# A change to a kernel

A Trainium2 kernel in raw Bass. Each change is traced through the code before it is run; then its result is given, and at the end why.

## The inputs

From the reference program:

~~~python
D_MODEL = 1024
BATCH = 1
SEQ = 1024
DEPTH = 2
CTX_LEN = 256
GRID_W = 64
HEAD_DIM = 64
A_Q_HEADS = 8
A_KV_HEADS = 2
A_GROUP = A_Q_HEADS // A_KV_HEADS
WINDOW = 128
ATTN_BLOCK = 128
ROPE_BASE = 10000.0
GLA_HEADS = 4
GLA_DK = 64
GLA_DV = 128
GLA_RANK = 16
GLA_TAU = 16.0
GLA_CHUNK = 64
A_Q_W = A_Q_HEADS * HEAD_DIM
A_KV_W = A_KV_HEADS * HEAD_DIM
GLA_K_W = GLA_HEADS * GLA_DK
GLA_V_W = GLA_HEADS * GLA_DV
EVEN_SPLITS = (A_Q_W, A_KV_W, A_KV_W, GLA_K_W, GLA_K_W, GLA_V_W, GLA_V_W, 2 * GLA_RANK)
EVEN_IN = sum(EVEN_SPLITS)
MIX_W = A_Q_W + GLA_V_W
CONV_W = 3
N_GROUPS = 4
EXPERTS_PER_GROUP = 8
N_EXPERTS = N_GROUPS * EXPERTS_PER_GROUP
TOP_K = 2
D_EXPERT = 512
MOE_BLOCK = 128
N_EVEN = (DEPTH + 1) // 2
N_ODD = DEPTH // 2
DEEPNORM_ALPHA = (2.0 * DEPTH) ** 0.25
DEEPNORM_BETA = (8.0 * DEPTH) ** -0.25
LN_EPS = 1e-5
RMS_EPS = 1e-6
kernel_name = 'hybrid_dit_swa_gla_shortconv_hmoe'
_drawn_inputs = setup_inputs
def setup_inputs(seed: int = 0) -> dict:
    key = jax.random.key(seed)
    ks = jax.random.split(key, 25)
    D = D_MODEL
    def nrm(k, shape, s):
        return jax.random.normal(k, shape, jnp.float32) * s
    return {
        'x': nrm(ks[0], (BATCH, SEQ, D), 1.0),
        'c': nrm(ks[1], (BATCH, D), 1.0),
        'ctx': nrm(ks[2], (BATCH, CTX_LEN, D), 1.0),
        'c_ctx': nrm(ks[3], (D,), 1.0),
        'w_in_even': nrm(ks[4], (N_EVEN, D, EVEN_IN), D ** -0.5),
        'w_out_even': nrm(ks[5], (N_EVEN, MIX_W, D), MIX_W ** -0.5 * DEEPNORM_BETA),
        'attn_sink': nrm(ks[6], (N_EVEN, A_Q_HEADS), 1.0),
        'gla_wa2': nrm(ks[7], (N_EVEN, 2, GLA_RANK, GLA_K_W), GLA_RANK ** -0.5),
        'gla_ba': nrm(ks[8], (N_EVEN, 2, GLA_K_W), 0.1),
        'gla_norm_w': 1.0 + nrm(ks[9], (N_EVEN, GLA_V_W), 0.02),
        'w_in_odd': nrm(ks[10], (N_ODD, D, 3 * D), D ** -0.5),
        'conv_w': nrm(ks[11], (N_ODD, CONV_W, D), CONV_W ** -0.5),
        'conv_b': nrm(ks[12], (N_ODD, D), 0.02),
        'w_out_odd': nrm(ks[13], (N_ODD, D, D), D ** -0.5 * DEEPNORM_BETA),
        'ada_w': nrm(ks[14], (DEPTH, D, 6 * D), 0.5 * D ** -0.5),
        'ada_b': nrm(ks[15], (DEPTH, 6 * D), 0.02),
        'ln_w': 1.0 + nrm(ks[16], (DEPTH, 2, D), 0.02),
        'ln_b': nrm(ks[17], (DEPTH, 2, D), 0.02),
        'router_wg': nrm(ks[18], (DEPTH, D, N_GROUPS), D ** -0.5),
        'router_bg': nrm(ks[19], (DEPTH, N_GROUPS), 0.01),
        'router_we': nrm(ks[20], (DEPTH, D, N_EXPERTS), D ** -0.5),
        'router_be': nrm(ks[21], (DEPTH, N_EXPERTS), 0.01),
        'moe_w1': nrm(ks[22], (DEPTH, N_EXPERTS, D, D_EXPERT), D ** -0.5),
        'moe_w3': nrm(ks[23], (DEPTH, N_EXPERTS, D, D_EXPERT), D ** -0.5),
        'moe_w2': nrm(ks[24], (DEPTH, N_EXPERTS, D_EXPERT, D), D_EXPERT ** -0.5 * DEEPNORM_BETA),
    }
def setup_inputs(seed=0):
    import zlib
    import numpy as np
    out = dict(_drawn_inputs(seed))
    spreads = {}
    factors = {'ctx': 7.578,
     'c_ctx': 4.34,
     'attn_sink': 64.0,
     'gla_wa2': 6.463,
     'gla_ba': 8.0,
     'gla_norm_w': 64.0,
     'conv_b': 21.867,
     'ada_b': 3.816,
     'router_bg': 58.212,
     'router_be': 56.04}
    for name, (base, spread) in spreads.items():
        noise = np.random.default_rng([zlib.crc32(name.encode()), seed]).standard_normal(out[name].shape)
        drawn = base * np.exp(spread * noise) if base else spread * noise
        out[name] = __import__('jax').numpy.asarray(drawn.astype(out[name].dtype))
    for name, factor in factors.items():
        out[name] = (out[name] * factor).astype(out[name].dtype)
    return out
~~~

## The kernel

This version passes the check below. Parts that the changes do not touch are left out, as marked.

~~~python
from contextlib import ExitStack
import numpy as np
import concourse.bass as bass
from concourse import mybir
D, SEQ, CTX, DEPTH = 1024, 1024, 256, 2
P = 128
NT, NTC = SEQ // P, (SEQ + CTX) // P
KC = D // P
EVEN_IN = 2336
Q0, K0, V0, GQ0, GK0, GV0, R0, G0 = 0, 512, 640, 768, 1024, 1280, 1792, 2304
HEADS, HD = 8, 64
GH, DV = 4, 128
NE, NG, DE = 32, 4, 512
CAPS = [64, 64, 288, 256, 256, 160] + [128] * 5 + [64] * 13 + [32] * 8
STEPS = [(0, 1), (16, 17), (10,), (7,), (15, 30, 31), (9,), (4,), (4,), (13, 26, 27), (6,), (8,), (18, 19), (3,), (3,),
         (20, 21), (14, 28, 29), (2,), (2,), (2, 11, 24), (22, 23), (5,), (5, 12, 25)]
NB = len(STEPS)
BASE, GROUPS, FIRST, LAST = [None] * NE, [], {}, {}
for _b, _places in enumerate(STEPS):
# ... lines 20 to 27 left out
    if len({w for _, _, w in _group}) > 1:
# ... lines 29 to 31 left out
for _b in range(NB + 1):
    _new = [q for q in STEPS[_b] if FIRST[q] == _b] if _b < NB else []
# ... lines 34 to 42 left out
for _n, _piece in enumerate(PIECES):
    _slot = _n
    if _n >= SLOTS:
        _, _, _slot, BEFORE[_n] = _held.pop(0)
# ... lines 47 to 56 left out
OVER, OVER_TURN = 24, 6
TABLE = NB + OVER + 4
# ... lines 59 to 117 left out
def program(nc, T, out):
# ... lines 119 to 122 left out
    with ctx:
        sems = {}
        def S(name):
            if name not in sems:
                sems[name] = ctx.enter_context(nc.semaphore(name))
            return sems[name]
        def sb(name, shape, dt=f32):
            return ctx.enter_context(nc.sbuf_tensor(name, shape, dt))
        def hold(eng):
            eng.sem_inc(S("held"), 1)
        class Steps:
            def __init__(self, eng, name):
                self.eng, self.sem, self.n = eng, S(name), 0
# ... lines 136 to 138 left out
            def wait(self):
                self.eng.wait_ge(self.sem, self.n)
# ... lines 141 to 144 left out
        gate = sb("gate", [P, 2, D])
# ... lines 146 to 180 left out
        nmin, rsum, rden = (col(6).rearrange("p (j g) -> p j g", j=3) for _ in range(3))
# ... lines 182 to 187 left out
        sd, rs, nm = (col(2) for _ in range(3))
# ... lines 189 to 196 left out
        ov = ints[:, 104:130]
# ... lines 198 to 244 left out
        w13_over = [at(bigA, 4096 * n, KC, 512) for n in range(2)]
        w2_over = at(bigA, 16384, DE // P, D)
# ... lines 247 to 255 left out
        pair = [at(bigA, o, 2, D) for o in (17408, 19456, 21504, 0, 2048, 4096, 6144, 8192)]
        row_at = [blocks[:, 12 + t, :] for t in range(4)] + [hh[:, t] for t in range(4, NT)]
        diag0 = lnwb[:, :].rearrange("p (j k n) -> p j k n", j=2, k=KC)
        diag1 = at(bigA, 10240, 2, KC, P)
        zt1 = [bigA[:, 12288 + D * j:12288 + D * (j + 1)] for j in range(2)]
        chosen = route[:, 0:256]
        logit = route[:, 256:544].rearrange("p (t n) -> p t n", t=NT)
        pick = route[:, 544:1056].rearrange("p (k t e) -> p k t e", k=2, t=NT)
        SEL = 6
        hits, rest_l = at(bigB, 9760, SEL, NE), at(bigB, 9760 + SEL * NE, SEL, NE)
        g_dif, g_exp = at(bigB, 8516, NT, NG), at(bigB, 8548, NT, NG)
        g_key, g_hot = at(bigB, 8580, SEL, NG), at(bigB, 8580 + SEL * NG, SEL, NG)
        gmax, kmax, pgrp, top1, top2, dlt, ex, w0 = (bigB[:, 8628 + 8 * n:8636 + 8 * n] for n in range(8))
        ahead = at(bigB, 4096, NT + 1, NE)
        rt = [at(bigB, 4608 + 256 * n, NT, NE) for n in range(4)]
        re32 = [bigB[:, 5632 + 32 * n:5664 + 32 * n] for n in range(7)]
        rows4 = bigB[0:NE, 5888:6016]
        spread = bigB[:, 6016:6112]
        col_e = [bigB[0:NE, 6112 + n:6113 + n] for n in range(10)]
        rov = at(bigB, 7168, OVER + 1, NE)
        lane_is = [at(bigB, 1024, NT, P), at(bigB, 3072, NT, P)]
        step_is = at(bigB, 7392, 16, TABLE)
        first_key, first_is = bigB[:, 6200:6216], at(bigB, 3072, NT, P)
        slot_f, lane_f, step_f = (at(bigB, 6144 + 16 * n, 16) for n in range(3))
        u1T = at(bigB, 0, KC, SEQ)
        zT = at(bigA, 4096, KC, SEQ)
        wc = [at(bigA, 12288 + 2560 * j, KC, 2 * P) for j in range(2)]
        wc_s1 = [at(bigA, 12288 + 2560 * j + 2048, 4, P) for j in range(2)]
        conv_in = at(bigA, 0, 2, SEQ + 2)
        part1, part2, part5 = normw[:, :], [at(bigA, 2304 + 512 * j, 512) for j in range(2)], at(bigA, 3328, 512)
        conv_y = cst[:, C_AT["cos"][0]:C_AT["cos"][0] + SEQ]
        SETS = [(cp, m) for cp in range(KC // 2) for m in (1, 2, 0)]
        SUM_BANK, SIDE_BANK, CROSS_BANK = (4, 0), (5, 1), (2, 3)
        u_sum2, u_sum3 = at(bigA, 17408, 4, 512), at(bigA, 19456, 4, 512)
        u_sum4 = [at(bigA, 23552, 2, 512), lowT[:, 0:8, :].rearrange("p (k h) i -> p k (h i)", k=2)]
        wout1 = at(bigB, 0, KC, D)
        block = ctx.enter_context(nc.Block())
        def state_at(s, c, q):
            return 2 * q + (c if s == 0 else 1 - c)
        PAIRS, SLOTS_ALL = 4 * NT, 4 * NT + 4
        def pair_at(p):
            n, r = p // 4, p % 4
            keys = [(k, t) for k, t in enumerate((n - 1, n, NT, NT + 1, n + 1)) if 0 <= t < NT or 2 <= k < 4]
            return n, r, keys, keys[0][0] * P, keys[-1][0] * P + P
        def gla_tiles(m):
            return (m, NT - 1 - m)
        ctx_tiles = [(NT, NT + 1), (NT + 1, NT)]
        def over_count(eng, l):
# ... lines 304 to 313 stand in the diff
        last_unit = {g: max(n for n, u in enumerate(units) if u[0] == g) for g in range(5)}
        sums_after = {8 + 3 * (i // 2) + i % 2: i for i in range(20)}
        gates_after, shared_from = 22, 24
        side_from = 26
        lots = {38: (0, 5), 42: (5, NTC)}
        lots_d = {41: (0, 5), 45: (5, NTC)}
        gate_order = [8, 9, 0, 7, 1, 6, 2, 5, 3, 4]
        def unit_cols(g, t):
            return groups[g] if t < NT else ctx_cols[g]
        def by_act(n):
            return n < shared_from or n % 2 == 0 and n <= last_unit[3]
        def evicted(n):
            return ("proj_a", sum(by_act(i) for i in range(n + 1))) if by_act(n) else \
                ("proj_d", sum(not by_act(i) for i in range(n + 1)))
        def unit_of(g, t):
            return units.index((g, t))
        n_act = sum(by_act(n) for n in range(len(units)))
        n_dve = len(units) - n_act
        def mod_of(l, sub, s=0):
            if l == 0 and sub == 0:
                return modc[:, 0, :, s], modc[:, 1, :, s]
            r = 6 * l + 3 * sub - 2
            return modx[:, r], modx[:, r + 1]
        def normed_mod(i):
            return lncol[:, i, 1], lncol[:, i, 0]
        def logits_at(t):
            return bank(5)[:, t * 36:(t + 1) * 36] if t < SEL else bank(4)[:, (t - SEL) * 36:(t - SEL + 1) * 36]
        def parts(ap):
            return [ap[:, k, :] for k in range(KC)]
        conv_order = [(s, n) for s in range(2) for n in (1, 2)]
        for _s in range(len(SETS)):
            conv_order += [(_s, n) for n in ((1, 2) if _s >= 2 else ()) + (6, 5, 7, 3, 4)]
        copy_order = [(s, n) for s, (_, m) in enumerate(SETS) for n in ((1, 2, 5) if m == 2 else (1, 2, 5, 4))]
        sum_order = [(s, n) for s, (_, m) in enumerate(SETS) for n in ((11, 22, 12, 21) if m == 2 else (11, 22, 12))]
        def conv_loaded(s):
            return S(f"w_in{s % 2}"), (48, 32)[s % 2] + 16 * (s // 2 + 1)
        def made(s, n):
            return S("conv_mm"), conv_order.index((s, n)) + 1
        def copied(s, n):
            return S("conv_a"), copy_order.index((s, n)) + 1
        def summed(s, n):
            return S("conv_d"), sum_order.index((s, n)) + 1
        def c21_done(s):
            return summed(s, 21) if SETS[s][1] == 2 else copied(s, 4)
        def conv_dst(s, row, half):
            cp, m = SETS[s]
            if m == 0:
                return zT[:, 2 * cp + row, 512 * half:512 * half + 512]
# ... lines 362 to 365 left out
        def _(sp):
            def load(dst, src, name, **how):
                sp.dma_start(dst, src, **how).then_inc(S(name), 16)
            def x_tile(t):
                if t >= 3:
                    sp.wait_ge(S("u_T"), t - 2)
                src = T["x"][0, t * P:(t + 1) * P, :] if t < NT else T["ctx"][0, (t - NT) * P:(t - NT + 1) * P, :]
                load(xring[t % 3], src, f"x_in{t % 3}")
            load(craw[:, 0, :], T["c"].rearrange("o (p k) -> (o p) k", k=KC), "cond_in")
            load(craw[:, 1, :], T["c_ctx"].rearrange("(p k) -> p k", k=KC), "cond_in")
            ada_k = [T["ada_w"][l].rearrange("(p k) n -> p k n", k=KC) for l in range(DEPTH)]
            for n in range(4):
                if n == 3:
                    x_tile(0)
                load(ada_first[:, 2 * n:2 * n + 2, :], ada_k[0][:, 2 * n:2 * n + 2, 0:2 * D], f"ada_in{n}")
                if n == 0:
                    load(cst[:, 0:C_FIRST], T["const_f"][:, 0:C_FIRST], "const_in")
                    for l in range(DEPTH):
                        load(biasc[:, l], T["ada_b"][l].rearrange("(m p k) -> p m k", m=6, k=KC), "bias_in")
            def w_in(g):
# ... lines 386 to 388 left out
                load(wring[:, g % 2, :, 0:w], T["w_in_even"][0].rearrange("(p k) n -> p k n", k=KC)[:, :, lo:lo + w],
                     f"w_in{g % 2}")
            def ada_part(n):
# ... lines 392 to 396 left out
                load(ada_ring[n % 4], ada_k[l][:, k:k + 2, m * D:(m + 1) * D], f"ada_in{n % 4}")
# ... lines 398 to 407 left out
            load(cst[:, C_FIRST:], T["const_f"][:, C_FIRST:], "const_in")
            sp.wait_ge(S("wa2_zero"), 1)
            load(wa2x[0:16, 0:256], T["gla_wa2"][0, 0], "wa2_in")
            load(wa2x[16:32, 256:512], T["gla_wa2"][0, 1], "wa2_in")
            load(wa2x[32:33, :], T["gla_ba"][0].rearrange("(o d) n -> o (d n)", o=1), "wa2_in")
            load(sink, T["attn_sink"][0:1, :].to_broadcast([P, HEADS]), "wa2_in")
            for m in range(3):
                load(convp[:, m, :], T["conv_w"][0, m].rearrange("(c p) -> p c", p=P), "wa2_in",
                     allow_slow_non_contiguous=True)
            load(convp[:, 3, :], T["conv_b"][0].rearrange("(c p) -> p c", p=P), "wa2_in",
                     allow_slow_non_contiguous=True)
            for i, name in enumerate(("ln_w", "ln_b")):
                load(lncol[:, 0:2, i], T[name][0].rearrange("j (p k) -> p j k", k=KC), "wa2_in")
                load(lncol[:, 2, i], T[name][1, 0].rearrange("(p k) -> p k", k=KC), "wa2_in")
# ... lines 422 to 429 left out
            load(normw[:, :], T["gla_norm_w"][0:1, :].to_broadcast([P, GH * DV]), "wa2_in")
            def ln_params(l, j):
                load(lnw, T["ln_w"][l, j:j + 1, :].to_broadcast([P, D]), "ln_in")
                load(lnb, T["ln_b"][l, j:j + 1, :].to_broadcast([P, D]), "ln_in")
            w_a = T["w_out_even"][0, 0:512].rearrange("(g r d) n -> g d r n", g=2, d=HD)
            for n, (t0, t1) in enumerate(WOUT_A):
                sp.wait_ge(S("g_o"), max(t0, t1) + 1)
                for g in range(2):
                    rows = slice(HD * g, HD * g + HD)
                    load(proj[rows, t0:t1 + 1:t1 - t0, 768:1792], w_a[g][:, 2 * n:2 * n + 2, :], "wout_in")
            sp.wait_ge(S("r_mm"), NT)
            load(wout_g, T["w_out_even"][0, 512:1024].rearrange("(p k) n -> p k n", k=4), "wout_g")
            sp.wait_ge(S("g_o"), NT)
            def router(l):
                load(wr[:, :, 0:NG], T["router_wg"][l].rearrange("(p k) n -> p k n", k=KC), "wr_in")
                load(wr[:, :, NG:], T["router_we"][l].rearrange("(p k) n -> p k n", k=KC), "wr_in")
                load(rbias[0:1, 0:NG], T["router_bg"][l:l + 1, :], "wr_in")
                load(rbias[0:1, NG:], T["router_be"][l:l + 1, :], "wr_in")
            def piece(l, n):
                m, h, q = PIECES[n]
                if n >= SLOTS:
                    m_was, h_was, q_was = BEFORE[n]
                    if m_was < 2:
                        sp.wait_ge(S(f"h_mm{l}"), 4 * LAST[q_was] + 2 * m_was + h_was + 1)
                    else:
                        sp.wait_ge(S(f"y_mm{l}"), LAST[q_was] + 1)
# ... lines 456 to 461 left out
                src = T[("moe_w1", "moe_w3", "moe_w2")[m]][l].rearrange("e (p h k) n -> p e h (k n)", p=P, h=2)[:, :, h]
                if q < 2:
                    src = src[:, q, :]
                else:
                    e = sp.value_load(order[0:1, q:q + 1], min_val=0, max_val=NE - 1)
                    src = src[:, bass.ds(e, 1), :].squeeze(1)
                slot = SLOT_OF[m, h, q][0]
                if slot >= 12:
                    dst = bigC[:, 2048 * (slot - 12):2048 * (slot - 11)]
                else:
                    b0, b1 = SLOT_BLOCKS[slot]
                    dst = bigA[:, D * b0:D * (b0 + 2)]
                    if b1 != b0 + 1:
                        dst, src = blocks[:, b0:b1 + 1:b1 - b0, :], src.rearrange("p (b n) -> p b n", b=2)
                load(dst, src, f"w_in_{slot}")
            for t in range(NT):
                if t >= 2:
                    sp.wait_ge(S("res"), t - 1)
                load(xin[:, t % 2], T["x"][0, t * P:(t + 1) * P, :], f"x_in{t % 2}")
                if t == 1:
                    sp.wait_ge(S("mix_T"), 1)
                    ln_params(0, 0)
                    router(0)
                    sp.wait_ge(S("mix_d"), NT)
                    piece(0, 0)
                if t == 3:
                    sp.wait_ge(S("mix_T"), 3)
                    piece(0, 1)
            for n in (2, 3):
                sp.wait_ge(S("mix_T"), NT + n - 3)
                piece(0, n)
            for l in range(DEPTH):
                def store(t):
                    sp.wait_ge(S("ln"), 2 * l * NT + t + 1)
                    sp.dma_start(h_dram[l][t * P:(t + 1) * P, :], hh[:, t]).then_inc(S("h_out"), 16)
                for t in range(NT - 1):
                    store(t)
                sp.wait_ge(S("nrm"), (2 * l + 1) * NT)
                for n in range(EARLY[l], 8):
                    piece(l, n)
                store(NT - 1)
                ln_params(l, 1)
                for n in range(8, len(PIECES)):
                    piece(l, n)
                    if n == WEIGHTS_OUT:
                        sp.wait_ge(S("routed"), 8 * l + 7)
                        sp.dma_start(w_dram[l], wts[:, :, :].rearrange("p k t -> p (k t)")).then_inc(S("h_out"), 16)
                    if n == WEIGHTS_IN:
                        sp.wait_ge(S("h_out"), 16 * (NT + 1) * (l + 1))
                        w_rows = w_dram[l].rearrange("(h i) (k t) -> i k h t", h=2, k=2)
                        for h in range(2):
                            load(row_w[:, h, :], w_rows[:, :, h, :], "wr_in")
                for n, slot in enumerate(ROW_SLOTS):
                    m, h, q = LAST_IN[slot]
                    sp.wait_ge(S(f"h_mm{l}"), 4 * LAST[q] + 2 * m + h + 1)
                    dst = blocks[:, 12 + 2 * n:14 + 2 * n, :] if n < 2 else hh[:, 2 * n:2 * n + 2]
# ... lines 518 to 539 stand in the diff
                def conv_weights(s):
                    cp, m = SETS[s]
                    load(wc[s % 2], w_odd[:, m, :, cp, :], f"w_in{s % 2}")
                sp.wait_ge(S(f"y_mm{l}"), NB)
                for t in range(NT):
                    rows = y_dram[l][t * 2 * P:(t + 1) * 2 * P, :].rearrange("(h p) n -> p h n", h=2)
                    if t == 0:
                        load(pair[0][:, :, 0:512], rows[:, :, 0:512], "w_in_0")
                        load(pair[0][:, :, 512:], rows[:, :, 512:], "w_in_8")
                    else:
                        load(pair[t], rows, f"w_in_{t}")
                if l == 0:
                    for s in range(2):
                        sp.wait_ge(S("comb"), 3 + s)
                        conv_weights(s)
                if l == DEPTH - 1:
                    for n, t in enumerate([*range(NT - 2), NT - 1, NT - 2]):
                        sp.wait_ge(S("ln"), (2 * l + 1) * NT + n + 1)
                        sp.dma_start(out[0, t * P:(t + 1) * P, :], hh[:, t]).then_inc(S("out_done"), 16)
                    sp.wait_ge(S("out_done"), 16 * NT)
                    return
                for s in range(2, len(SETS)):
                    sp.wait_ge(*made(s - 2, 4))
                    conv_weights(s)
                sp.wait_ge(S("ln"), 2 * NT)
                ln_params(1, 0)
                router(1)
                w_o = T["w_out_odd"][0].rearrange("(k p) n -> p k n", p=P)
                sp.wait_ge(*made(len(SETS) - 1, 2))
                load(wout1[:, :, 0:512], w_o[:, :, 0:512], "wout_in")
                sp.wait_ge(*made(len(SETS) - 1, 3))
                load(wout1[:, :, 512:], w_o[:, :, 512:], "wout_g")
                sp.wait_ge(S("z_ok"), KC)
                for n in range(EARLY[1]):
                    piece(1, n)
        @block.tensor
        def _(pe):
            mm, tp = nc.tensor.matmul, nc.tensor.transpose
            def transposes(src, b, n=KC):
                for k in range(n):
                    last = tp(bank(b + k // 4)[:, (k % 4) * P:(k % 4 + 1) * P], cols(src, n)[:, k, :], ident)
                return last
            def fill(b, n):
                for _ in range(n):
                    mm(bank(b), cc("ones"), cst[:, 0:512], start=True, stop=True, skip_group_check=True)
            pe.wait_ge(S("cond_ok"), 1)
            for k in range(KC):
                if k % 2 == 0:
                    pe.wait_ge(S(f"ada_in{k // 2}"), 16)
# ... lines 589 to 633 left out
            def gate_rows(n, diag, b):
                pe.wait_ge(S("diag"), n + 1)
                for h in range(2):
                    last = mm(bank(b + h), cc("ones"), diag[:, 4 * h:4 * h + 4, :], start=True, stop=True)
                last.then_inc(S("gate_rows"), 1)
            def side(t):
                if t == 0:
                    pe.wait_ge(S("gate_ev"), 2)
# ... lines 642 to 671 left out
            for n in range(len(units)):
# ... lines 673 to 675 left out
                if n == gates_after:
                    gate_rows(0, diag0[:, 0], 4)
                    gate_rows(1, diag0[:, 1], 6)
# ... lines 679 to 930 left out
            def moe(l):
# ... lines 932 to 958 left out
                def gathered_T(b, j, loads, at_=2):
                    pe.wait_ge(S(f"xg_in{l}_{j}"), 16 * loads)
                    transposes(xg[:, j], at_).then_inc(S(f"x_T{l}"), 1)
                def hidden_half(b, m):
# ... lines 963 to 967 left out
                    for h in range(2):
# ... lines 969 to 976 left out
                        last.then_inc(S(f"h_mm{l}"), 1)
# ... lines 978 to 982 left out
                def output(b):
# ... lines 984 to 998 left out
                    last.then_inc(S(f"y_mm{l}"), 1)
# ... lines 1000 to 1007 left out
                n_over = over_count(pe, l)
                for b in range(1, NB):
# ... lines 1010 to 1016 left out
                gated_T(NB - 1)
                output(NB - 1)
                def block_of(i, j):
# ... lines 1020 to 1022 left out
                    for m in range(2):
                        pe.wait_ge(S(f"w_over{l}_{m}"), 16 * (b + 1 - NB))
                        for k in range(KC):
                            last = mm(bank(m), xT[:, j, k, :], w13_over[m][:, k, :], start=(k == 0), stop=(k == KC - 1))
                        last.then_inc(S(f"h_mm{l}"), 2)
# ... lines 1028 to 1031 left out
                    pe.wait_ge(S(f"w_over{l}_2"), 16 * (b + 1 - NB))
                    for n in range(2):
                        for k in range(DE // P):
                            last = mm(bank(6 + n), gT[:, k, :], w2_over[:, k, n * 512:(n + 1) * 512], start=(k == 0),
                                      stop=(k == DE // P - 1))
                    last.then_inc(S(f"y_mm{l}"), 1)
                run_over(pe, n_over, block_of)
# ... lines 1039 to 1044 left out
                return wc[s % 2][:, 4 * half:4 * half + 4, row * P:(row + 1) * P]
            def conv_first(s):
                pe.wait_ge(*conv_loaded(s))
                if s >= 2:
                    pe.wait_ge(*c21_done(s - 2))
                product(s, SUM_BANK, quarter(s, 0, 0), lambda k: u1T[:, k, 0:512], True)
                if s >= 2:
                    pe.wait_ge(*summed(s - 2, 11))
                product(s, SIDE_BANK, quarter(s, 0, 1), lambda k: u1T[:, 4 + k, 0:512], True)
            def conv_rest(s):
                pe.wait_ge(S("u_sums"), 4)
                pe.wait_ge(*copied(s, 1))
                pe.wait_ge(S("w_sum"), 3 * s + 2)
                product(s, SUM_BANK, quarter(s, 0, 0), lambda k: u_sum2[:, k, :], False)
                if s >= 2:
                    pe.wait_ge(*summed(s - 2, 12))
                product(s, CROSS_BANK, wc_s1[s % 2], lambda k: u1T[:, k, 512:], True)
                pe.wait_ge(*copied(s, 2))
                product(s, SUM_BANK, quarter(s, 1, 0), lambda k: u_sum3[:, k, :], False)
                pe.wait_ge(*copied(s, 5))
                pe.wait_ge(S("w_sum"), 3 * s + 3)
                product(s, CROSS_BANK, quarter(s, 0, 1), lambda k: u1T[:, 4 + k, 512:], False)
                pe.wait_ge(*summed(s, 22))
                product(s, SUM_BANK, quarter(s, 1, 1), lambda k: u_sum4[k // 2][:, k % 2, :], False)
            def sum_at(t):
                return (4, 0)[t % 2]
            def residual_part(l, t):
                slot = ROW_SLOTS[t // 2]
                pe.wait_ge(S(f"w_in_{slot}"), filled(slot, l, FILLS[slot]))
                if t >= 2:
                    pe.wait_ge(S("nrm"), NT * (2 * l + 1) + t - 1)
                for n in range(2):
                    mm(bank(sum_at(t) + n), alpha_i[:, :], row_at[t][:, n * 512:(n + 1) * 512], start=True, stop=False,
                       skip_group_check=True)
            def combined(l, t):
                if t == 0:
                    pe.wait_ge(S("share_ok"), l + 1)
                if t >= 2:
                    residual_part(l, t)
                pe.wait_ge(S(f"w_in_{t}"), filled(t, l, FILLS[t]))
                for n in range(2):
                    if t == 0 and n:
                        pe.wait_ge(S("w_in_8"), filled(8, l, FILLS[8]))
                    for h in range(2):
                        last = mm(bank(sum_at(t) + n)[64 * h:64 * h + 64, :], share[:, t, h, :],
                                  pair[t][:, h, n * 512:(n + 1) * 512], start=False, stop=True, skip_group_check=True)
                last.then_inc(S("comb"), 1)
            def stream_T(t):
# ... lines 1093 to 1111 stand in the diff
            pe.wait_ge(S("tile_d"), NT + 4)
            conv_first(0)
            stream_T(NT - 1)
            conv_first(1)
            for s in range(len(SETS)):
                if s >= 2:
                    conv_first(s)
                conv_rest(s)
            odd_first()
            for t in range(1, NT):
                odd_product(t)
            last_rows(1)
            moe(1)
            for t in range(2):
                residual_part(1, t)
            for t in range(NT):
                combined(1, t)
        @block.scalar
        def _(act):
            A = Steps(act, "act_step")
            go = nc.scalar.activation
            def modulated(dst, b, mod, done, k0=0, k1=4):
                shift, scale = mod
                for k in range(k0, k1):
                    last = go(dst[k], bank(b + k // 4)[:, (k % 4) * P:(k % 4 + 1) * P], ACT.Identity,
                              bias=shift[:, k:k + 1], scale=scale[:, k:k + 1])
                last.then_inc(S(done), 1)
            def gate_row(n, j, b):
                act.wait_ge(S("gate_rows"), n + 1)
                dst = gate[:, j, :].rearrange("p (q k) -> p k q", k=KC)
                for h in range(2):
                    last = go(dst[:, 4 * h:4 * h + 4, :], bank(b + h).rearrange("p (k q) -> p k q", k=4), ACT.Copy)
                last.then_inc(S("gate_ev"), 1)
            act.wait_ge(S("cond_in"), 32)
            go(condx, craw, ACT.Exp, scale=-1.0).then_inc(S("cond_a"), 1)
            act.wait_ge(S("ada_mm"), 1)
            go(mrow, bank(0), ACT.Copy).then_inc(S("cond_a"), 1)
            act.wait_ge(S("cond_ok"), 2)
            def u_tile(t):
                act.wait_ge(S("u_T"), t + 1)
                dst, mod = parts(uT[:, :, t * P:(t + 1) * P]), mod_of(0, 0, int(t >= NT))
                modulated(dst, 4 + 2 * (t % 2), mod, "u_ev")
                if t >= 2:
                    modulated(dst, 4 + 2 * (t % 2), mod, "u_ev", 4, KC)
            u_tile(0)
            u_tile(1)
            for n, (g, t) in enumerate(units):
                if by_act(n):
# ... lines 1160 to 1164 left out
                if n == gates_after:
                    gate_row(0, 0, 4)
                    gate_row(1, 1, 6)
# ... lines 1168 to 1177 left out
                if n in lots:
# ... lines 1179 to 1181 left out
                    for i, home in enumerate(homes):
# ... lines 1183 to 1245 left out
            def ln(norm, t, src):
# ... lines 1247 to 1250 left out
                go(hh[:, t], src, ACT.Identity, bias=nm[:, j:j + 1], scale=rs[:, j:j + 1]).then_inc(S("nrm"), 1)
            def moe(l):
# ... lines 1253 to 1257 left out
                    modulated(parts(xT[:, j]), at_, mod_of(l, 1), done)
                def silu(b):
                    act.wait_ge(S(f"h_mm{l}"), 4 * b + 2)
                    go(sg, bank(0), ACT.Silu).then_inc(S(f"silu_a{l}"), 1)
                def gated(b):
                    act.wait_ge(S(f"g_T{l}"), b + 1)
                    go(gT[:, 0:2, :].rearrange("p k i -> p (k i)"), bank(4)[:, 0:256], ACT.Copy).then_inc(S(f"gT_ev{l}"), 1)
                act.wait_ge(S(f"x_T{l}"), 1)
                modulated(parts(xT[:, 0]), 6, mod_of(l, 1), f"xT_ev{l}")
                modulated(parts(xT[:, 0]), 6, mod_of(l, 1), f"xT_ev{l}", 4, KC)
                silu(0)
                gated(0)
                rows_T(1, 1)
                n_over = over_count(act, l)
                for b in range(1, NB):
                    act.wait_ge(S(f"g_d{l}"), b)
                    silu(b)
                    if b >= 2:
                        gated(b - 1)
                    rows_T(b + 1, (b + 1) % 2)
                gated(NB - 1)
                def block_of(i, j):
                    b = 2 * i + j
                    act.wait_ge(S(f"g_d{l}"), b)
                    silu(b)
                    rows_T(b + 1, 1 - j)
                    gated(b)
                run_over(act, n_over, block_of)
            def router_rows(l, t):
                act.wait_ge(S("tile_T"), 2 * NT * l + t + 1)
                modulated(hT[l][t % 2], 6, normed_mod(2 * l), "tile_a")
            def mixed_T(t):
                act.wait_ge(S("mix_T"), t + 1)
                if t >= 2:
                    act.wait_ge(S("out_mm"), 2 * t - 2)
                go(mixT[:, t % 2].rearrange("p k i -> p (k i)"), bank(4), ACT.Copy).then_inc(S("mix_a"), 1)
            mixed_T(0)
            for t in range(NT):
                if t + 1 < NT:
                    mixed_T(t + 1)
                if t:
                    router_rows(0, t - 1)
                ln(0, t, zt0[t % 2])
            router_rows(0, NT - 1)
            moe(0)
            def combined(l, t):
                ln(2 * l + 1, t, banks[(2, 0)[t % 2]][:, :])
            def stream_T(t):
# ... lines 1306 to 1315 stand in the diff
            def conv_copies(s):
                cp, m = SETS[s]
                act.wait_ge(*made(s, 1))
                if s:
                    act.wait_ge(*summed(s - 1, 11))
                go(part1, bank(SUM_BANK[s % 2]), ACT.Copy).then_inc(S("conv_a"), 1)
                act.wait_ge(*made(s, 6))
                if s >= 2:
                    act.wait_ge(*summed(s - 2, 12))
                go(part2[s % 2], bank(SUM_BANK[s % 2]), ACT.Copy).then_inc(S("conv_a"), 1)
                act.wait_ge(*made(s, 5))
                if s:
                    act.wait_ge(*summed(s - 1, 22))
                go(part5, bank(CROSS_BANK[s % 2]), ACT.Copy).then_inc(S("conv_a"), 1)
                if m != 2:
                    act.wait_ge(*made(s, 4))
                    if m == 1 and cp:
                        act.wait_ge(S("z_ok"), 2 * cp)
                    go(conv_dst(s, 1, 0), bank(SUM_BANK[s % 2]), ACT.Copy).then_inc(S("conv_a"), 1)
            for s in range(len(SETS)):
                conv_copies(s)
            for t in range(NT):
                if t:
                    router_rows(1, t - 1)
                ln(2, t, zt1[t % 2])
            router_rows(1, NT - 1)
            moe(1)
            for t in range(NT):
                combined(1, t)
        @block.vector
        def _(dve):
            V = Steps(dve, "dve_step")
            v = nc.vector
            v.memset(wa2x[:, :], 0.0).then_inc(S("wa2_zero"), 1)
            v.memset(epsc[:, 0:1], LN_EPS)
            V(v.memset(epsc[:, 1:2], RMS_EPS))
            V(v.memset(cond[:, :, :], 0.0))
            def modulated(dst, b, mod, done):
                shift, scale = mod
                for k in range(4, KC):
                    last = v.tensor_scalar(dst[k], bank(b + 1)[:, (k - 4) * P:(k - 3) * P],
                                           scale[:, k:k + 1], shift[:, k:k + 1], MUL, ADD)
                last.then_inc(S(done), 1)
            def gate_diag(dst, r):
                for k in range(KC):
                    last = v.tensor_scalar(dst[:, k, :], ident, modx[:, r, k:k + 1], None, MUL)
                last.then_inc(S("diag"), 1)
            dve.wait_ge(S("cond_a"), 1)
# ... lines 1364 to 1433 left out
            for n, (g, t) in enumerate(units):
# ... lines 1435 to 1438 left out
                if n == side_from - 2:
                    dve.wait_ge(S("gate_ev"), 2)
# ... lines 1441 to 1450 left out
            def score_max(p, g):
# ... lines 1452 to 1455 left out
                hold(v)
# ... lines 1457 to 1472 left out
            def carry(n, f, b):
# ... lines 1474 to 1478 left out
                src, dst = 2 * q + f, (2 * q + 1, 2 * (1 - q))[f]
                for s in range(2):
                    c = f if s == 0 else 1 - f
                    for r in range(2):
                        last = v.scalar_tensor_tensor(states[:, s, dst, r, :], states[:, s, src, r, :],
# ... lines 1484 to 1494 left out
            def masked(m):
                mask = cst[:, C_AT["causal0"][0]:C_AT["causal1"][1]].bitcast(i32).rearrange("p (s i) -> p s i", s=2)
                for u in range(2):
                    dve.wait_ge(S("g_a"), 2 * m + u + 1)
                    hold(v)
# ... lines 1500 to 1561 left out
            for i, (l, sub) in enumerate(((0, 1), (1, 0), (1, 1))):
# ... lines 1563 to 1640 left out
            def moe(l):
# ... lines 1642 to 1690 left out
                V(v.tensor_scalar(rest, rest, -1.0, float(P * NB), MUL, ADD))
# ... lines 1692 to 1756 left out
                V(v.tensor_tensor(rov[0:1], wide(incl[0:1, :].unsqueeze(1), [1, OVER + 1, NE]),
                                  wide(cc("iota")[0:1, 0:OVER + 1].unsqueeze(2), [1, OVER + 1, NE]), ALU.is_le))
                V.wait()
                V(red(off[0:1, 0:OVER + 1], rov[0:1], AX.X, ADD))
                V.wait()
                V(v.tensor_scalar(off[0:1, 0:OVER + 1], off[0:1, 0:OVER + 1], float(NE - 1), None, MIN))
                V.wait()
                dve.wait_ge(S("ln"), 2 * l * NT + 1)
                v.tensor_copy(ov[0:1, 0:OVER + 1], off[0:1, 0:OVER + 1])
                v.tensor_copy(ov[0:1, OVER + 1:OVER + 2], incl[0:1, NE - 1:NE]).then_inc(S("routed"), 1)
# ... lines 1767 to 1769 left out
                def gate_up(b):
                    dve.wait_ge(S(f"silu_a{l}"), b + 1)
                    dve.wait_ge(S(f"h_mm{l}"), 4 * b + 4)
# ... lines 1773 to 1781 left out
                def scattered(b):
                    dve.wait_ge(S(f"y_mm{l}"), b + 1)
                    if b >= 2:
                        dve.wait_ge(S(f"y_out{b % 2}"), 16 * (NB // 2 * l + b // 2))
# ... lines 1786 to 1790 left out
                n_over = over_count(dve, l)
                for b in range(1, NB):
# ... lines 1793 to 1796 left out
                    if l == 0 and b == NB - 1:
                        gate_diag(diag1[:, 0], 4 + 2)
                        gate_diag(diag1[:, 1], 4 + 5)
                    if b >= 2:
                        scattered(b - 1)
                gated(NB - 1)
                scattered(NB - 1)
                def block_of(i, j):
# ... lines 1805 to 1808 left out
                    dve.wait_ge(S(f"y_mm{l}"), b + 1)
                    dve.wait_ge(S(f"y_out{j}"), 16 * (NB // 2) * (l + 1))
                    dve.wait_ge(S(f"over_step{l}"), 3 * (b - NB) + 3)
                    output(j)
                run_over(dve, n_over, block_of)
# ... lines 1814 to 1870 left out
            def tap(c, n):
                par = convp[:, n, c:c + 1]
                src = conv_in[:, c % 2, n:n + SEQ]
                if n == 0:
                    V(v.tensor_scalar(conv_y, src, par, None, MUL))
                else:
                    V(v.scalar_tensor_tensor(conv_y, src, par, conv_y, MUL, ADD))
# ... lines 1878 to 1945 left out
        def _(pool):
# ... lines 1947 to 2008 left out
            def moe(l):
                pool.wait_ge(S("routed"), 8 * l + 3)
                pool.wait_ge(S("h_out"), 16 * ((NT + 1) * l + NT))
                def gather(j, rows):
                    pool.indirect_dma_start(out=xg[:, j], out_offset=None, in_=h_dram[l],
                                            in_offset=bass.IndirectOffsetOnAxis(ap=rows, axis=0),
                                            bounds_check=SEQ - 1, oob_is_err=False).then_inc(S(f"xg_in{l}_{j}"), 16)
                def scatter(j, rows, name):
                    pool.indirect_dma_start(out=y_dram[l], out_offset=bass.IndirectOffsetOnAxis(ap=rows, axis=0),
# ... lines 2018 to 2022 left out
                n_over = over_count(pool, l)
                for b in range(NB):
# ... lines 2025 to 2035 left out
                pool.wait_ge(S(f"y_ev{l}"), 2 * NB)
                scatter((NB - 1) % 2, rows_of[:, NB - 1:NB], f"y_out{(NB - 1) % 2}")
                for j in range(2):
                    pool.wait_ge(S(f"xg_in{l}_{j}"), 16 * (NB // 2 + 1))
                pool.sem_inc(S(f"over_step{l}"), 6)
                def block_of(i, j):
                    b = 2 * i + j
                    pool.wait_ge(S(f"y_out{j}"), 16 * (NB // 2) * (l + 1))
                    pool.tensor_copy(sidx[:, j:j + 1], rows_of[:, bass.ds(b, 1)]).then_inc(S(f"over_step{l}"), 1)
                    pool.tensor_copy(gidx[:, j:j + 1], tok[:, bass.ds(b + 2, 1)]).then_inc(S(f"over_step{l}"), 1)
                    pool.wait_ge(S(f"x_T{l}"), b + 1)
                    pool.wait_ge(S(f"over_step{l}"), 3 * (b - NB) + 8)
                    hold(pool)
                    gather(j, gidx[:, j:j + 1])
                    pool.wait_ge(S(f"y_ev{l}"), 2 * (b + 1))
                    hold(pool)
                    scatter(j, sidx[:, j:j + 1], f"y_over{l}")
                    pool.wait_ge(S(f"xg_in{l}_{j}"), 16 * (i + 2))
                    pool.wait_ge(S(f"y_over{l}"), 16 * (b + 1 - NB))
                    pool.sem_inc(S(f"over_step{l}"), 1)
                run_over(pool, n_over, block_of)
# ... lines 2057 to 2103 left out
_INS = ["x", "c", "ctx", "c_ctx", "w_in_even", "w_out_even", "attn_sink", "gla_wa2", "gla_ba", "gla_norm_w", "w_in_odd",
        "conv_w", "conv_b", "w_out_odd", "ada_w", "ada_b", "ln_w", "ln_b", "router_wg", "router_bg", "router_we",
        "router_be", "moe_w1", "moe_w3", "moe_w2"]
def kernel(**inputs):
# ... lines 2108 to 2110 left out
    arrays, T = {}, {}
    tables = {"const_f": constants(), "const_i": row_numbers(), "const_t": np.full((TABLE * P, 1), ROWS, np.int32)}
    for name in _INS + list(tables):
        a = np.ascontiguousarray(inputs[name] if name in inputs else tables[name])
        arrays[f"in_{name}"] = a
        T[name] = nc.dram_tensor(f"in_{name}", a.shape, mybir.dt.from_np(a.dtype), kind="ExternalInput").ap()
    out = nc.dram_tensor("out_0", (1, SEQ, D), mybir.dt.float32, kind="ExternalOutput").ap()
    program(nc, T, out)
    r = _run(nc, [arrays], core_ids=[0])
    return r.results[0]["out_0"]
~~~

## The check

Each version is built for the chip and then run in the instruction-level simulator with its race detector on. The run must end, and the outputs must be finite and agree with the reference within bounds. A version can fail by a data race, a semaphore race, a deadlock, NaN or inf, wrong values, a read of memory that it has not written, or a refusal by the build. The simulator fills memory that was never written with NaN and refuses most reads of bytes that still belong to an earlier tile. The race detector takes semaphore waits and drains, with what follows from them, as order. Queue order serves between TensorE's matmuls and transposes, except in the row-tile case below; on another engine it does not order a compute instruction's write after an earlier compute instruction's read, whatever the distance. It also counts as data races, when nothing orders them, two engines on one PSUM bank and 32-partition quadrant, reads included; two matmuls from different row tiles of one tiling mode into one bank and quadrant; and two Pool instructions in which different Q7 cores both read or both write the same 16 partitions, the cores being counted from each operand's start partition. A wait on an engine's compute instruction covers its earlier compute instructions. Most reads of SBUF or PSUM bytes last written under another tensor's name are refused, padding included.

## Change 1, to the kernel above

~~~diff
--- before.py
+++ after.py
@@ -304,10 +304,11 @@
             eng.wait_ge(S("routed"), 8 * l + 8)
             return eng.value_load(ov[0:1, OVER + 1:OVER + 2], min_val=0, max_val=OVER)
         def run_over(eng, n_over, block_):
-            with eng.Fori(0, OVER // OVER_TURN) as i:
-                with eng.If(OVER_TURN * i < n_over):
-                    for j in range(OVER_TURN):
-                        block_(OVER_TURN // 2 * i + NB // 2 + j // 2, j % 2)
+            with eng.If(0 < n_over):
+                with eng.Fori(0, OVER // OVER_TURN) as i:
+                    with eng.If(OVER_TURN * i < n_over):
+                        for j in range(OVER_TURN):
+                            block_(OVER_TURN // 2 * i + NB // 2 + j // 2, j % 2)
         groups = [(0, 512), (512, 512), (2048, 288), (1536, 512), (1024, 512)]
         ctx_cols = [None, (512, 256), (2304, 32), (1536, 256), (1024, 512)]
         units = [(g, t) for g in range(5) for t in range(NTC) if t < NT or g]
@@ -518,22 +519,23 @@
                     load(dst, h_dram[l][2 * n * P:2 * (n + 1) * P, :].rearrange("(t p) n -> p t n", p=P), f"w_in_{slot}")
                 sp.wait_ge(S("routed"), 8 * l + 8)
                 n_over = sp.value_load(ov[0:1, OVER + 1:OVER + 2], min_val=0, max_val=OVER)
-                with sp.Fori(0, OVER // OVER_TURN) as i:
-                    with sp.If(OVER_TURN * i < n_over):
-                        sp.wait_ge(S(f"h_mm{l}"), 4 * NB)
-                        sp.wait_ge(S(f"y_mm{l}"), NB)
-                        for o in [OVER_TURN * i + j for j in range(OVER_TURN)]:
-                            e = sp.value_load(ov[0:1, bass.ds(o, 1)], min_val=0, max_val=NE - 1)
-                            for m, name in enumerate(("moe_w1", "moe_w3", "moe_w2")):
-                                src = T[name][l].rearrange("e (p k) n -> p e (k n)", p=P)
-                                if m < 2:
-                                    sp.wait_ge(S(f"h_mm{l}"), 4 * (o + NB) - 2 + 2 * m)
-                                else:
-                                    sp.wait_ge(S(f"y_mm{l}"), o + NB)
+                with sp.If(0 < n_over):
+                    with sp.Fori(0, OVER // OVER_TURN) as i:
+                        with sp.If(OVER_TURN * i < n_over):
+                            sp.wait_ge(S(f"h_mm{l}"), 4 * NB)
+                            sp.wait_ge(S(f"y_mm{l}"), NB)
+                            for o in [OVER_TURN * i + j for j in range(OVER_TURN)]:
+                                e = sp.value_load(ov[0:1, bass.ds(o, 1)], min_val=0, max_val=NE - 1)
+                                for m, name in enumerate(("moe_w1", "moe_w3", "moe_w2")):
+                                    src = T[name][l].rearrange("e (p k) n -> p e (k n)", p=P)
+                                    if m < 2:
+                                        sp.wait_ge(S(f"h_mm{l}"), 4 * (o + NB) - 2 + 2 * m)
+                                    else:
+                                        sp.wait_ge(S(f"y_mm{l}"), o + NB)
+                                    hold(sp)
+                                    load((w13_over[0], w13_over[1], w2_over)[m].rearrange("p k n -> p (k n)"), src[:, bass.ds(e, 1), :].squeeze(1), f"w_over{l}_{m}")
+                                sp.wait_ge(S(f"y_over{l}"), 16 * (o + 1))
                                 hold(sp)
-                                load((w13_over[0], w13_over[1], w2_over)[m].rearrange("p k n -> p (k n)"), src[:, bass.ds(e, 1), :].squeeze(1), f"w_over{l}_{m}")
-                            sp.wait_ge(S(f"y_over{l}"), 16 * (o + 1))
-                            hold(sp)
                 for j in range(2):
                     sp.wait_ge(S(f"y_out{j}"), 16 * (NB // 2) * (l + 1))
                 w_odd = T["w_in_odd"][0].rearrange("(p k) (m c n) -> p m k c n", k=KC, m=3, n=2 * P)
@@ -1093,19 +1095,19 @@
                 pe.wait_ge(S("nrm"), NT + t + 1)
                 n = NT + t
                 if t < 2:
-                    pe.wait_ge(S("gate_ev"), t + 3)
+                    pe.wait_ge(S("gate_ev"), 4)
                 else:
                     pe.wait_ge(S("tile_a"), n - 1)
                     pe.wait_ge(S("tile_d"), n - 1)
                 transposes(hh[:, t], (2, 6)[t % 2]).then_inc(S("tile_T"), 1)
             moe(0)
+            gate_rows(2, diag1[:, 0], 2)
             for t in range(2):
                 residual_part(0, t)
-            gate_rows(2, diag1[:, 0], 2)
+            pe.wait_ge(S("gate_ev"), 3)
+            gate_rows(3, diag1[:, 1], 2)
             for t in range(NT):
                 combined(0, t)
-                if t == 0:
-                    gate_rows(3, diag1[:, 1], 6)
                 if t:
                     stream_T(t - 1)
             pe.wait_ge(S("tile_a"), NT + 4)
@@ -1306,10 +1308,9 @@
                 act.wait_ge(S("tile_T"), NT + t + 1)
                 modulated(parts(u1T[:, :, t * P:(t + 1) * P]), (2, 6)[t % 2], normed_mod(1), "tile_a")
             gate_row(2, 0, 2)
+            gate_row(3, 1, 2)
             for t in range(NT):
                 combined(0, t)
-                if t == 0:
-                    gate_row(3, 1, 6)
                 if t:
                     stream_T(t - 1)
             stream_T(NT - 1)
~~~

### Trace

1. Hunks in order.
 - `run_over`: `with eng.If(0 < n_over)` now encloses the `Fori` on tensor, scalar, vector and pool. The body and the index are unchanged.
 - SP overflow loop: the same enclosing `If`. The waits, loads and `hold(sp)` calls are only indented.
 - PE `stream_T`: for t < 2 the wait on `gate_ev` becomes 4 instead of `t + 3`.
 - PE after `moe(0)`: `gate_rows(2, diag1[:, 0], 2)` moves before the two `residual_part` calls. A wait `gate_ev` 3 is added, and `gate_rows(3, diag1[:, 1], ...)` moves from after `combined(0, 0)`, banks 6 and 7, to before the loop, banks 2 and 3.
 - Act: `gate_row(3, 1, 2)` moves from after `combined(0, 0)` to directly after `gate_row(2, 0, 2)`. It reads banks 2 and 3 and writes `gate[:, 1]`.

2. Overflow `If`. With `n_over` = 0 the old loop made four trips (24 // 6), each skipping its body. The new code skips the loop. With `n_over` = 7, trips 0 and 1 run (0 < 7, 6 < 7) and trips 2 and 3 do not, as before. Every engine takes `n_over` from the same word, `ov[0:1, OVER + 1:OVER + 2]`, after `routed` reaches `8 * l + 8`, so all five agree. No increment outside the body is skipped: `pool.sem_inc(S(f"over_step{l}"), 6)` stands before the helper. An `If` inside a `Fori` already stood there; a `Fori` inside an `If` is new nesting, and the page on the language names no limit. Nothing printed makes it fail.

3. Does the pair of gate rows deadlock? PE: `gate_rows(2)` waits `diag` 3, then raises `gate_rows` to 3. Act `gate_row(2, 0, 2)` waits for 3, copies, and raises `gate_ev` to 3 (two rows came in layer 0's projections). PE then passes `wait_ge(S("gate_ev"), 3)`, makes row 3 after `diag` 4, and raises `gate_rows` to 4. Act copies and raises `gate_ev` to 4. `stream_T(0)` and `stream_T(1)` then pass with 4. DVE makes both diagonals at `b == NB - 1` in its own loop, before its output of that step, so it waits on nothing new. No cycle.

4. Are banks 2 and 3 free for `gate_rows(2)`, now issued earlier? Their last use is the transpose of the rows one step ahead, `gathered_T(..., at_=2)`. Act evicts in `rows_T(b + 1, ...)` before `gated(NB - 1)`, and `gated` raises `gT_ev`. PE's `output(NB - 1)` needs that `gT`, though its wait line is left out; a wait on Act's increment covers Act's earlier reads. DVE's share of the eviction stands in left-out lines of its loop, before its own `gated(NB - 1)`. The two residual parts that formerly came first wait only on `w_in_{slot}` for t = 0 and 1, a load that SP issues after an `h_mm` count, which says nothing about banks 2 and 3. So the move removes no printed order on them. Row 3 in the same banks follows `gate_ev` 3, which Act's `last.then_inc` raises after both halves are read. `stream_T(0)` in banks 2 and 3 waits for 4. The banks are in order.

5. Residual banks: t = 0 uses 4 and 5, t = 1 uses 0 and 1, disjoint from 2 and 3. `combined(0, 0)` writes 4 and 5. Banks 6 and 7 now receive nothing before `stream_T(1)`, which comes after `combined(0, 2)`. By then `comb` depends on pair loads behind `y_out`, so DVE's reading of 6 and 7 is over.

6. `diag1` sits at bigA 10240 to 12288. Pairs end at 10240 and `wc` starts at 12288, so an earlier read by `gate_rows(3)` meets no writer. Later `zT` (4096 to 12288) still follows it.

7. Now the SBUF target: is `gate[:, 1]` free when Act writes it early? `gate` has two rows only, `sb("gate", [P, 2, D])`. Row 1 was filled in layer 0 by `gate_row(1, 1, 6)`. Row 3's diagonal comes from `gate_diag(diag1[:, 1], 4 + 5)`, that is modulation 9, the gate of layer 1's second sublayer; so `gate[:, 1]` is the expert gate. Where is layer 0's used? After `combined`, `ln(2 * l + 1, t, banks[...])` reads the PSUM sums straight away, and those are `alpha_i` times rows plus `share` times `pair`. `share` works per token, so a per-feature gate cannot enter there. It has to be multiplied in before the rows go to `y_dram`, which is DVE's `output` evicting banks 6 and 7 in `scattered(b)`. The body of `output` is left out, but the printed dataflow leaves no other place in the forward path unless the weights were prescaled, which no printed line does.

8. Is DVE's last such read ordered before Act's write? DVE's sequence is: loop to `b = NB - 1` = 21, `gate_diag` twice (raising `diag` to 4), `scattered(20)`, then `gated(21)`, then `scattered(21)`, which waits `y_mm` 22 and reads `gate[:, 1]`. The wait on `diag` 4 covers only what precedes the diagonals, so neither `scattered(20)` nor `scattered(21)` by that route. PE raises `y_mm` to 22 at the end of `output(21)` and moves on. What PE meets before `gate_rows(3)`: `diag` 3, `w_in_{ROW_SLOTS[0]}`, `gate_ev` 3, `diag` 4. The row load is issued by SP before its waits on `y_out`, after an `h_mm` count. None follows `y_ev` of step 21. Act's own waits are `gate_rows` 3 and 4, and its last `gated(21)` needs only PE's `g_T`.

9. In the earlier order, Act's `ln` of tile 0 came before `gate_row(3)`, and PE's `gate_rows(3)` followed `combined(0, 0)`, which waits `w_in_0`; SP issues that load after `y_out` of both lanes reaches `16 * (NB // 2)`, the scatter waits `y_ev` 44, so DVE's last read was closed. That chain went with the move. If overflow blocks run, the last block's `output(j)` on DVE has the same gap, since PE does not wait for its `y_ev` after the loop.

10. In time, nothing printed holds PE's row products and Act's copies until DVE has evicted the last [128, 1024] outputs, so no order excludes an overlap; in one, part of step 21's rows could take the wrong gate. A detector that works from order reports it on any schedule.

11. Weighing. The nested `If`, the banks and the `gate_ev` counts hold. The unordered pair is Act's write of `gate[:, 1]` in `gate_row(3, 1, 2)` against DVE's read of it in `scattered(NB - 1)`. It rests on the inferred use of the gate in the left-out `output`. The forecast is a data race on `gate`, with wrong values only as a lesser alternative.

Verdict before the run: it fails with a data race (chance of passing: 12 in 100).

### Result

The version failed with a data race.

~~~text
RaceCondition: Single-core race (core 0)
WRITE(gate) without proper synchronization with prior op READ(gate) which is DVE instruction #1118, but this WRITE is only synchronized with DVE instructions through #1117.
Prior Instruction I-19276 : DVE TensorTensor wait:S[y_out1]>=160 out=[dt.float32@bigB_set+5120:[[10240, 128], [1, 512]]] in=[dt.float32@bank3_set:[[1024, 128], [1, 512]], dt.float32@gate_set+1024:[[2048, 128], [1, 512]]] op=AluOpType.mult  update:S[y_ev0]++1
Current Instruction I-16488 : ACT Activation wait:S[gate_rows]>=4 out=[dt.float32@gate_set+1024:[[2048, 128], [1, 4], [8, 128]]] in=[dt.float32@bank1_set:[[1024, 128], [1, 512]], 0, 1, 0] func=ActivationFunctionType.Copy 
~~~

## Why change 1 failed

Another version passed the same check. Against the failing version:

~~~diff
--- before.py
+++ after.py
@@ -1095,19 +1095,19 @@
                 pe.wait_ge(S("nrm"), NT + t + 1)
                 n = NT + t
                 if t < 2:
-                    pe.wait_ge(S("gate_ev"), 4)
+                    pe.wait_ge(S("gate_ev"), t + 3)
                 else:
                     pe.wait_ge(S("tile_a"), n - 1)
                     pe.wait_ge(S("tile_d"), n - 1)
                 transposes(hh[:, t], (2, 6)[t % 2]).then_inc(S("tile_T"), 1)
             moe(0)
-            gate_rows(2, diag1[:, 0], 2)
             for t in range(2):
                 residual_part(0, t)
-            pe.wait_ge(S("gate_ev"), 3)
-            gate_rows(3, diag1[:, 1], 2)
+            gate_rows(2, diag1[:, 0], 2)
             for t in range(NT):
                 combined(0, t)
+                if t == 0:
+                    gate_rows(3, diag1[:, 1], 6)
                 if t:
                     stream_T(t - 1)
             pe.wait_ge(S("tile_a"), NT + 4)
@@ -1308,9 +1308,10 @@
                 act.wait_ge(S("tile_T"), NT + t + 1)
                 modulated(parts(u1T[:, :, t * P:(t + 1) * P]), (2, 6)[t % 2], normed_mod(1), "tile_a")
             gate_row(2, 0, 2)
-            gate_row(3, 1, 2)
             for t in range(NT):
                 combined(0, t)
+                if t == 0:
+                    gate_row(3, 1, 6)
                 if t:
                     stream_T(t - 1)
             stream_T(NT - 1)
~~~

The message names the pair. `gate_set+1024` is `gate[:, 1]`, since a row of `gate` holds D = 1024. The reader waits on `y_out1` for 160, and `16 * (NB // 2 * l + b // 2)` with l = 0 and b = 21 is 16 × 10. It is therefore the gate multiplication of `scattered(NB - 1)`, first half. The writer waits on `gate_rows` for 4, so it is `gate_row(3, 1, 2)`.

That call overwrites layer 0's expert gate with the next layer's. `diag` 4 comes before `scattered(20)` on DVE. Act's wait on `gate_rows` 4 brings it, through the `gT_ev` that PE's `output(21)` needs, only to DVE's `gated(21)`, which fits "through #1117". PE raises `y_mm` to 22 and goes on; nothing printed makes PE or Act wait for step 21's `y_ev0`.

The repair puts `gate_rows(3, diag1[:, 1], 6)` after `combined(0, 0)` and `gate_row(3, 1, 6)` after Act's `combined(0, 0)`. PE's `w_in_0` wait then follows SP's wait on `y_out` 16 × 11, hence the last scatter and its `y_ev0` wait for 44. This cures the race. The passing order protected the same write this way.

A chip would be exposed too: the Trainium skill's architecture page says engines run in parallel and unsynchronised access to one memory is a real hazard. Wrong rows on a chip: not run.

The trace in hindsight. No conclusion in the steps is false; step 6's "Pairs end at 10240" is loose, since three pairs lie at 17408 to 23552, also clear of `diag1`. Steps 8 and 9 decided it: the last DVE read lies behind `y_mm` 22 with nothing of PE or Act waiting for it, and the old chain ran through `w_in_0`, `y_out` and `y_ev` 44. Recounted: NB = 22, 2 × NB = 44, 16 × 11 = 176.

Step 7 inferred the gate's use from the left-out `output`; the message confirms it with `op=AluOpType.mult` on `gate_set+1024`. Step 4 also rested on left-out waits; the message reports nothing on banks 2 and 3, but a run that stopped at this race does not settle them. The nested `If` stays in the passing version, so step 2's doubt is settled for the check. The overflow gap of step 9 is not shown run; the repair's chain covers it through SP's `y_over` wait.

To carry over. When a write that refills a reused SBUF row is moved ahead of a step, list every other engine's last read of the old contents and find the wait that reached it; if that wait came through the step passed over, such as a load behind a scatter, the order is lost.
